# First mixer stage: start-up load order, tile-major gated input projection, and sixteen convolution staging slots with new hazard keys

A Trainium2 kernel in raw Bass for eight cores, reviewed for correctness before it was run.

## The reference

~~~python
import math
import jax, jax.numpy as jnp
from jax import lax
import numpy as np
D_MODEL = 1024
BATCH = 8
SEQ = 2048
DEPTH = 2
N_META = 16
D_A = D_MODEL // 2
D_B = D_MODEL // 2
CONV_A_WIDTH = 31
POOL_WINDOWS = (2, 4, 8, 16)
N_POOL = len(POOL_WINDOWS)
POOL_C = D_B // N_POOL
D_IN_AB = 2 * D_A + D_B
D_C = D_MODEL
CONV_C_WIDTH = 3
D_IN_C = 3 * D_C
D_FF = 2816
CONV_F_WIDTH = 3
DEEPNORM_ALPHA = (2.0 * DEPTH) ** 0.25
DEEPNORM_BETA = (8.0 * DEPTH) ** -0.25
LN_EPS = 1e-5
N_EVEN = (DEPTH + 1) // 2
N_ODD = DEPTH // 2
kernel_name = "hybrid_conformer_pool_shortconv_encoder"
def layer_norm(x, g, b):
    x32 = x.astype(jnp.float32)
    mu = jnp.mean(x32, axis=-1, keepdims=True)
    var = jnp.mean(jnp.square(x32 - mu), axis=-1, keepdims=True)
    y = (x32 - mu) * lax.rsqrt(var + LN_EPS) * g.astype(jnp.float32) + b.astype(jnp.float32)
    return y.astype(x.dtype)
def dwconv(x, w, b):
    k = w.shape[0]
    pad = k // 2
    y = lax.conv_general_dilated(
        x, w[:, None, :].astype(x.dtype), window_strides=(1,), padding=[(pad, pad)],
        dimension_numbers=("NWC", "WIO", "NWC"), feature_group_count=x.shape[-1])
    return y + b
def multiscale_pool(u):
    bsz, length = u.shape[0], u.shape[1]
    u32 = u.astype(jnp.float32)
    csum = jnp.concatenate(
        [jnp.zeros((bsz, 1) + u.shape[2:], jnp.float32), jnp.cumsum(u32, axis=1)], axis=1)
    t = jnp.arange(length)
    outs = []
    for g, w in enumerate(POOL_WINDOWS):
        lo = jnp.clip(t - w // 2, 0, length)
        hi = jnp.clip(t + (w - w // 2), 0, length)
        s = jnp.take(csum[:, :, g], hi, axis=1) - jnp.take(csum[:, :, g], lo, axis=1)
        cnt = (hi - lo).astype(jnp.float32)
        outs.append(s / cnt[None, :, None] - u32[:, :, g])
    return jnp.stack(outs, axis=2).astype(u.dtype)
def mixer_ab(x, w_in, b_in, conv_w, conv_b, n_g, n_b, pool_w, pool_scale, w_out, b_out):
    bsz, length, _ = x.shape
    h = x @ w_in + b_in
    a_val, a_gate, u_b = jnp.split(h, [D_A, 2 * D_A], axis=-1)
    a = a_val * jax.nn.sigmoid(a_gate)
    a = dwconv(a, conv_w, conv_b)
    a = jax.nn.silu(layer_norm(a, n_g, n_b))
    p = multiscale_pool(u_b.reshape(bsz, length, N_POOL, POOL_C))
    p = jnp.einsum("blgc,gcd->blgd", p, pool_w).reshape(bsz, length, D_B) * pool_scale
    return jnp.concatenate([a, p], axis=-1) @ w_out + b_out
def mixer_c(x, w_in, b_in, conv_w, conv_b, w_out, b_out):
    h = x @ w_in + b_in
    bg, cg, v = jnp.split(h, 3, axis=-1)
    y = bg * dwconv(cg * v, conv_w, conv_b)
    return y @ w_out + b_out
def conv_glu(x, w_up, b_up, conv_w, conv_b, w_down, b_down):
    h = x @ w_up + b_up
    g, v = jnp.split(h, 2, axis=-1)
    g = dwconv(g, conv_w, conv_b)
    return (jax.nn.silu(g) * v) @ w_down + b_down
def setup_inputs(seed: int = 0) -> dict:
    key = jax.random.key(seed)
    ks = iter(jax.random.split(key, 40))
    nrm = lambda shape, s: jax.random.normal(next(ks), shape, jnp.float32) * s
    d = D_MODEL
    return {
        "x": nrm((BATCH, SEQ, d), 1.0),
        "meta_tokens": nrm((N_META, d), 1.0),
        "w_in_ab": nrm((N_EVEN, d, D_IN_AB), d ** -0.5),
        "b_in_ab": nrm((N_EVEN, D_IN_AB), 0.02),
        "conv_a_w": nrm((N_EVEN, CONV_A_WIDTH, D_A), CONV_A_WIDTH ** -0.5),
        "conv_a_b": nrm((N_EVEN, D_A), 0.02),
        "norm_a_g": 1.0 + nrm((N_EVEN, D_A), 0.05),
        "norm_a_b": nrm((N_EVEN, D_A), 0.02),
        "pool_w": nrm((N_EVEN, N_POOL, POOL_C, POOL_C), POOL_C ** -0.5),
        "pool_scale": 1.0 + nrm((N_EVEN, D_B), 0.1),
        "w_out_ab": nrm((N_EVEN, D_A + D_B, d), (D_A + D_B) ** -0.5 * DEEPNORM_BETA),
        "b_out_ab": nrm((N_EVEN, d), 0.02),
        "w_in_c": nrm((N_ODD, d, D_IN_C), d ** -0.5),
        "b_in_c": nrm((N_ODD, D_IN_C), 0.02),
        "conv_c_w": nrm((N_ODD, CONV_C_WIDTH, D_C), CONV_C_WIDTH ** -0.5),
        "conv_c_b": nrm((N_ODD, D_C), 0.02),
        "w_out_c": nrm((N_ODD, D_C, d), D_C ** -0.5 * DEEPNORM_BETA),
        "b_out_c": nrm((N_ODD, d), 0.02),
        "mix_ln_g": 1.0 + nrm((DEPTH, d), 0.05),
        "mix_ln_b": nrm((DEPTH, d), 0.02),
        "ffn_w_up": nrm((DEPTH, d, 2 * D_FF), d ** -0.5),
        "ffn_b_up": nrm((DEPTH, 2 * D_FF), 0.02),
        "ffn_conv_w": nrm((DEPTH, CONV_F_WIDTH, D_FF), CONV_F_WIDTH ** -0.5),
        "ffn_conv_b": nrm((DEPTH, D_FF), 0.02),
        "ffn_w_down": nrm((DEPTH, D_FF, d), D_FF ** -0.5 * DEEPNORM_BETA),
        "ffn_b_down": nrm((DEPTH, d), 0.02),
        "ffn_ln_g": 1.0 + nrm((DEPTH, d), 0.05),
        "ffn_ln_b": nrm((DEPTH, d), 0.02),
    }
def reference(x, meta_tokens, w_in_ab, b_in_ab, conv_a_w, conv_a_b, norm_a_g, norm_a_b,
              pool_w, pool_scale, w_out_ab, b_out_ab, w_in_c, b_in_c, conv_c_w, conv_c_b,
              w_out_c, b_out_c, mix_ln_g, mix_ln_b, ffn_w_up, ffn_b_up, ffn_conv_w,
              ffn_conv_b, ffn_w_down, ffn_b_down, ffn_ln_g, ffn_ln_b):
    bsz = x.shape[0]
    meta = jnp.broadcast_to(meta_tokens[None].astype(x.dtype), (bsz, N_META, x.shape[-1]))
    h = jnp.concatenate([meta, x], axis=1)
    for i in range(DEPTH):
        if i % 2 == 0:
            j = i // 2
            m = mixer_ab(h, w_in_ab[j], b_in_ab[j], conv_a_w[j], conv_a_b[j], norm_a_g[j],
                         norm_a_b[j], pool_w[j], pool_scale[j], w_out_ab[j], b_out_ab[j])
        else:
            j = i // 2
            m = mixer_c(h, w_in_c[j], b_in_c[j], conv_c_w[j], conv_c_b[j], w_out_c[j], b_out_c[j])
        h = layer_norm(DEEPNORM_ALPHA * h + m, mix_ln_g[i], mix_ln_b[i])
        f = conv_glu(h, ffn_w_up[i], ffn_b_up[i], ffn_conv_w[i], ffn_conv_b[i],
                     ffn_w_down[i], ffn_b_down[i])
        h = layer_norm(DEEPNORM_ALPHA * h + f, ffn_ln_g[i], ffn_ln_b[i])
    return h[:, N_META:]
~~~

## The kernel before

This version passed the check below.

Parts that the change does not touch are left out, as marked.

~~~python
import sys
import numpy as np
from contextlib import ExitStack
import concourse.bass as bass
import concourse.mybir as mybir
from concourse.bass_utils import run_bass_kernel_spmd
F32 = mybir.dt.float32
BF16 = mybir.dt.bfloat16
AF = mybir.ActivationFunctionType
ALU = mybir.AluOpType
D = 1024
NCH = 8
SEQ = 2048
NMETA = 16
T = SEQ + NMETA
TT = 344
NT = 6
HT = 3 * TT
TW = 348
CUT = {"m0": 1032, "f0": 1031, "m1": 1030, "f1": 1029}
ENDS = {"f0": 1032, "m1": 1031, "f1": 1030}
LAST = 1917
POINTS = sorted({0, TT, 2 * TT, HT + TT, HT + 2 * TT, LAST, T} | set(CUT.values()))
NSEG = len(POINTS) - 1
def out_tiles(stage):
    B = CUT[stage]
    return [(0, TT), (TT, 2 * TT), (2 * TT, B), (B, HT + TT), (HT + TT, HT + 2 * TT), (HT + 2 * TT, T)]
def in_tiles(stage):
    B = ENDS[stage]
# ... lines 30 to 33 left out
DFF = 2816
NFC = 22
ALPHA = 4.0 ** 0.25
EPS = 1e-5
HALO = 15
HX = 16
PH = 4
NB = 9
HB_T = HT // PH
TB_T = TT // PH
XQ = HB_T + 2 * HX // PH
XP = [0, 352, 700, HT, HT + HX, HT + TT, HT + 2 * TT, T]
PVECS = [
# ... lines 47 to 51 left out
PCOL = {}
# ... lines 53 to 56 left out
NPCOL = _c
DCOL = {"hbg": 0, "hbv": 4, "ag": 8, "cc": 8 + 32, "eps": 8 + 64, "w1b": 8 + 65, "psc": 8 + 65 + 44, "sab": 8 + 65 + 48}
NDCOL = 8 + 65 + 44 + 4 + 4
GA_M0IN, GA_M0OUT, GA_F0UP, GA_M1IN, GA_M1OUT, GA_F1UP = 0, 6, 10, 32, 44, 48
NGA = 70
# ... lines 62 to 67 left out
def _phase_bias(v):
    return np.ascontiguousarray(np.tile(v.reshape(16, 32), (1, PH)).T)
def _tap_table(w):
# ... lines 71 to 78 left out
    mask = np.tile(np.eye(32, dtype=np.float32), (PH, 1))
# ... lines 80 to 158 left out
class Sched:
    ENGS = ("pe", "act", "dve", "pool", "sp")
# ... lines 161 to 274 left out
    def emit(self, eng, handle, sems):
        for o in self.ops:
            if o.eng != eng:
                continue
            held = o.waits[-1:] if eng in ("act", "dve") and o.dma is None and o.fn is not None else []
            for key, v in o.waits[:len(o.waits) - len(held)]:
                handle.wait_ge(sems[key], v)
# ... lines 282 to 286 left out
            elif o.signal:
                inst.then_inc(sems[eng], 1)
def tile_ranges(lo, hi, n):
    step = (hi - lo + n - 1) // n
    out = []
# ... lines 292 to 297 left out
def build(n_stages=4, max_ops=None):
    nc = bass.Bass("TRN2", target_bir_lowering=False, dynamic_dma_scratch_size=8192)
    S = Sched()
    es = ExitStack()
    def dram(name, shape, kind):
        return nc.dram_tensor(name, shape, F32, kind=kind).ap()
# ... lines 304 to 309 left out
    NTAB = 16 * NB * PH
    ttab_d = dram("ttab", [128, NTAB + 32], "ExternalInput")
    outT = dram("outT", [128, NCH, SEQ], "ExternalOutput")
    xd = nc.dram_tensor("xd", [2, 4, 128, PH, XQ], BF16, kind="Internal").ap()
    cd = nc.dram_tensor("cd", [2, 16, 128, HB_T], F32, kind="Internal").ap()
    def sb(name, shape, dt):
        return es.enter_context(nc.sbuf_tensor(name, shape, dt))
    hb = sb("hb", [128, NCH, T], BF16)
    hr = sb("hr", [128, NCH, T], F32)
    HW = T - min(CUT.values())
    ARENA_E = NFC * HW
    arena = sb("arena", [128, ARENA_E], BF16)
    ringA = sb("ringA", [128, 4, 8, 256], BF16)
    RB_SLOTS = 3
    ringB = sb("ringB", [128, RB_SLOTS, NFC, 128], BF16)
    PT = sb("PT", [128, NPCOL], F32)
    DT = sb("DT", [128, NDCOL], F32)
    CT = sb("CT", [128, 128], F32)
# ... lines 328 to 335 left out
    ZZ_KEYS = [("zb", c) for c in range(NCH)] + [("zsq", c) for c in range(NCH)]
    st = sb("st", [128, 1, 2, TW], F32)
    NTF = 4
    tf = sb("tf", [128, NTF, 352], F32)
    GW = HW + 3
# ... lines 341 to 344 left out
    ps = [es.enter_context(nc.psum_tensor(f"ps{i}", [128, 512], F32)) for i in range(8)]
    def aview(off, c, w):
        return arena[:, off:off + c * w].rearrange("p (c w) -> p c w", c=c)
    AW = HT + 2 * HALO
    AQ = 4 * PH * XQ
# ... lines 350 to 355 left out
    HSK = [[], [("g2", 0, y) for y in range(5)], [("g2", 1, y) for y in range(5)], ["wtab", "mask"]]
    tflat = tf.rearrange("p a w -> p (a w)")
    TFK = [("tf", i) for i in range(NTF)]
# ... lines 359 to 368 left out
    MXK = [("mxg", g) for g in range(16)]
# ... lines 370 to 374 left out
    CVW = HW + 3
# ... lines 376 to 382 left out
    RB_KEYS = [("rB", s) for s in range(RB_SLOTS)]
# ... lines 384 to 390 left out
    NGBANK = 6
# ... lines 392 to 420 left out
    b_use = {"i": 0}
    def a_prefetch(upto):
        while ring["a_next"] <= min(upto, len(a_order) - 1):
            n = ring["a_next"]
# ... lines 425 to 428 left out
            ring["a_next"] += 1
    def a_group(expect, ahead=3):
        n = a_use["i"]
        assert a_order[n] == expect, (n, a_order[n], expect)
# ... lines 433 to 455 left out
    def hr_keys(c, a, b):
        return [("hr", c, i) for i in segs(a, b)]
    def mm_hb(pe, bk, wslot, c0, a, b):
        inst = None
        for kc in range(8):
            inst = pe.matmul(bk[:, 0:b - a], wslot[:, kc, c0:c0 + 128], hb[:, kc, a:b],
                             start=(kc == 0), stop=(kc == 7))
        return inst
    def mm_generic(pe, bk, n, wslot, c0, src, nk, sa):
        inst = None
        for kc in range(nk):
# ... lines 467 to 504 left out
    def ln_pieces(it, split=False):
# ... lines 506 to 561 left out
        return [piece0] + [(lambda c=c: chunk(c)) for c in range(nch)]
    def ln_chain(items, base=1, per=13, split0=True, stride=1, merge=1, lead=0):
        if not lead:
            ln_prelude(items[0])
# ... lines 566 to 595 left out
    STAGES = ("m0", "f0", "m1", "f1")
    def main_ln_item(ln_idx, t, final, span=None):
# ... lines 598 to 620 left out
        def store(c0=0, c1=NCH):
            o0 = max(a, NMETA)
            S.op("sp", lambda e: e.dma_start(out=outT[:, c0:c1, o0 - NMETA:b - NMETA], in_=hr[:, c0:c1, o0:b]),
                 reads=[k for ks in keys[c0:c1] for k in ks], dma="osem")
        return dict(src=src, keys=keys, nch=NCH, n=b - a, ones=ones8, epi=epi,
                    add=((lambda c: pcol("b_out_ab", c)) if ln_idx == 0 else (lambda c: dcol("cc", (ln_idx - 1) * 8 + c))),
                    sab=lambda: dcol("sab", ln_idx), outs=[] if final else [("hb", i) for i in segs(a, b)],
                    after=(store if final and (span is None or span[1] != T) else None))
    def out_proj(h, src, first_group, ln_idx, final, side=(), mid=None, **chain):
        side = list(side)
        otl = out_tiles(STAGES[ln_idx])
        lo = otl[3 * h][0]
        tiles = [h * 3 + i for i in range(3)]
        fold = ln_idx == 0
        n0 = a_use["i"]
        slots = [a_group(first_group + gi, ahead=3 - gi) for gi in range(4)] if mid else []
        order = [(gi, t) for t in tiles for gi in range(4)] if mid else [(gi, t) for gi in range(4) for t in tiles]
        for gi, t in order:
            if mid:
                wslot, wk = slots[gi]
            elif t == tiles[0]:
                wslot, wk = a_group(first_group + gi)
            if True:
                a, b = otl[t]
                n = b - a
                for ocl in range(2):
                    oc = gi * 2 + ocl
                    bk, kb = bank()
                    S.op("pe", lambda pe, bk=bk, ocl=ocl, a=a, n=n, wslot=wslot: mm_generic(pe, bk, n, wslot, ocl * 128, src, 8, a - lo),
                         reads=[wk] + [("msrc", c, t) for c in range(8)], writes=[kb])
                    if fold:
                        S.op("dve", lambda e, bk=bk, oc=oc, a=a, b=b, n=n: e.scalar_tensor_tensor(
                            out=hr[:, oc, a:b], in0=hr[:, oc, a:b], scalar=ALPHA, in1=bk[:, 0:n], op0=ALU.mult, op1=ALU.add),
                            reads=[kb] + hr_keys(oc, a, b), writes=hr_keys(oc, a, b))
                    else:
                        S.op("dve", lambda e, bk=bk, oc=oc, a=a, b=b, n=n: e.scalar_tensor_tensor(
                            out=hr[:, oc, a:b], in0=hr[:, oc, a:b], scalar=dcol("ag", (ln_idx - 1) * 8 + oc), in1=bk[:, 0:n],
                            op0=ALU.mult, op1=ALU.add),
                            reads=[kb, "DT"] + hr_keys(oc, a, b), writes=hr_keys(oc, a, b))
                S.pe_unit()
                if mid and t == tiles[2]:
                    a_prefetch(n0 + 4 + gi)
                if side:
                    side.pop(0)()
                if mid and t == tiles[0] and gi == 3:
                    ln_chain([main_ln_item(ln_idx, t, final)], base=2, per=5, merge=3, lead=1)
                    mid()
        while side:
            side.pop(0)()
        ln_chain([main_ln_item(ln_idx, t, final) for t in (tiles[1:] if mid else tiles)], **chain)
    def load_x(i):
        a, b = XP[i], XP[i + 1]
        S.op("pool", lambda e: e.dma_start(out=hb[:, :, a:b], in_=xT[:, :, a:b], max_dma_last_dim=4096),
             writes=[("hbx", i)], dma=("s_xb", i))
    def load_xf(i):
        a, b = XP[i], XP[i + 1]
        S.op("sp", lambda e: e.dma_start(out=hr[:, :, a:b], in_=xT[:, :, a:b]), writes=[("xf", i)], dma=("s_xf", i))
    def cast_x(i):
        a, b = XP[i], XP[i + 1]
        for eng, c0 in (("act", 0), ("dve", 4)):
            if eng == "act":
                S.op("act", lambda e: e.activation(out=hb[:, 0:4, a:b], in_=hr[:, 0:4, a:b], func=AF.Copy),
                     reads=[("xf", i)] + [k for c in range(4) for k in hr_keys(c, a, b)], writes=[("hbx", i)])
            else:
                S.op("dve", lambda e: e.tensor_copy(out=hb[:, 4:8, a:b], in_=hr[:, 4:8, a:b]),
                     reads=[("xf", i)] + [k for c in range(4, 8) for k in hr_keys(c, a, b)], writes=[("hby", i)])
    def load_hr(t0, n):
        for t in range(t0, t0 + n):
            a, b = t * TT, (t + 1) * TT
            S.op("pool", lambda e, a=a, b=b: e.dma_start(out=hr[:, :, a:b], in_=xT[:, :, a:b]),
                 writes=[k for c in range(NCH) for k in hr_keys(c, a, b)] + (MXK if t == 3 else []), dma=("s_x", t))
    def build_mx(g):
        b = 0
        while b < NB:
            n = min(NB - b, 16 - (g * NB + b) % 16)
            S.op("dve", lambda e, b=b, n=n: e.tensor_tensor(
                out=mx_run(g * NB + b, n).rearrange("p (k m) -> p k m", m=32),
                in0=mask[:, :].unsqueeze(1).to_broadcast([128, n * PH, 32]),
                in1=wtab[:, (g * NB + b) * PH:(g * NB + b + n) * PH].unsqueeze(2).to_broadcast([128, n * PH, 32]), op=ALU.mult),
                reads=["wtab", "mask"], writes=[("mxg", g)])
            b += n
    def stage_m0(h, ph):
        lo, hi = h * HT, (h + 1) * HT
        elo, ehi = lo, min(T, hi + HALO)
        col = lambda tok: tok - lo + HALO
        itiles = tile_ranges(elo, ehi, 3)
        otiles = [(t * TT, (t + 1) * TT, t) for t in range(h * 3, h * 3 + 3)]
        xlo, xhi = max(0, lo - HX), min(T, hi + HX)
        atiles = [(xlo, xlo + 352), (xlo + 352, xlo + 700), (xlo + 700, xhi)]
        ukeys = lambda j: [("ubuf", j, x) for x in (0, 1, 2, "pad")]
        def p_in():
            z = 0 if h == 0 else XQ - HX // PH
            S.op("pool", lambda e: e.memset(abuf[:, :, :, z:z + HX // PH], 0.0), writes=[("abuf", j, "pad") for j in range(4)])
            for j in range(4):
                wslot, wk = a_group(GA_M0IN + j)
                for ti, (a, b) in enumerate(atiles):
                    n = b - a
                    bg_, kg = bank()
                    bv_, kv = bank()
                    S.op("pe", lambda pe, bg_=bg_, a=a, b=b, wslot=wslot: mm_hb(pe, bg_, wslot, 0, a, b),
                         reads=[wk] + hb_keys(a, b), writes=[kg])
                    S.op("pe", lambda pe, bv_=bv_, a=a, b=b, wslot=wslot: mm_hb(pe, bv_, wslot, 128, a, b),
                         reads=[wk] + hb_keys(a, b), writes=[kv])
                    th, kth = tfslot()
                    vh, kvh = tfslot()
                    S.op("act", lambda e, bg_=bg_, th=th, n=n, j=j: e.activation(out=th[:, 0:n], in_=bg_[:, 0:n], func=AF.Tanh,
                                                                                bias=dcol("hbg", j), scale=0.5),
                         reads=[kg, "DT"], writes=[kth])
                    S.op("act", lambda e, bv_=bv_, vh=vh, n=n, j=j: e.activation(out=vh[:, 0:n], in_=bv_[:, 0:n], func=AF.Identity,
                                                                                bias=dcol("hbv", j), scale=0.5),
                         reads=[kv, "DT"], writes=[kvh])
                    t0, t1 = (a - lo + HX) // PH, (b - lo + HX) // PH
                    S.op("dve", lambda e, th=th, vh=vh, n=n, j=j, t0=t0, t1=t1: e.scalar_tensor_tensor(
                        out=abuf[:, j, :, t0:t1],
                        in0=th[:, 0:n].rearrange("p (t q) -> p q t", q=PH), scalar=1.0,
                        in1=vh[:, 0:n].rearrange("p (t q) -> p q t", q=PH), op0=ALU.add, op1=ALU.mult),
                        reads=[kth, kvh], writes=[("abuf", j, ti)])
                    S.pe_unit()
                S.op("sp", lambda e, j=j: e.dma_start(out=xd[h, j], in_=abuf[:, j, :, :]),
                     reads=[("abuf", j, x) for x in (0, 1, 2, "pad")], writes=[("xd", h, j)], dma=("dXw", j))
                for q in range(PH):
                    S.op("sp", lambda e, j=j, q=q: e.dma_start(
                        out=xq[q * 32:q * 32 + 32, j * 4:j * 4 + 4, :],
                        in_=xd[h, j].rearrange("(k c) q t -> c k q t", k=4)[:, :, q, :]),
                        reads=[("xd", h, j)], writes=[("xq", j, q)], dma=("dX", j))
        def p_u():
            pc = 0 if h == 0 else AW - HALO
            if h == 1:
                S.op("pool", lambda e: e.tensor_copy(out=ubuf[:, :, HALO - 8:HALO], in_=ubuf[:, :, HALO + HT - 8:HALO + HT]),
                     reads=[("ubuf", j, x) for j in range(4) for x in range(3)], writes=[("ubuf", j, "pad") for j in range(4)])
            S.op("pool", lambda e: e.memset(ubuf[:, :, pc:pc + HALO], 0.0), writes=[("ubuf", j, "pad") for j in range(4)])
            for i in range(2):
                wslot, wk = a_group(GA_M0IN + 4 + i)
                for ti, (a, b) in enumerate(itiles):
                    n = b - a
                    for jl in range(2):
                        j = 2 * i + jl
                        bu, ku = bank()
                        S.op("pe", lambda pe, bu=bu, a=a, b=b, wslot=wslot, jl=jl: mm_hb(pe, bu, wslot, jl * 128, a, b),
                             reads=[wk] + hb_keys(a, b), writes=[ku])
                        S.op("act", lambda e, bu=bu, n=n, j=j, a=a: e.activation(out=ubuf[:, j, col(a):col(a) + n], in_=bu[:, 0:n],
                                                                                func=AF.Identity, bias=pcol("b_in_ab", 8 + j), scale=1.0),
                             reads=[ku, "PT"], writes=[("ubuf", j, ti)])
                    S.pe_unit()
                for g in ((1,), (2, 3))[i]:
# ... lines 766 to 771 left out
        def pool_list():
            return [(lambda a=a, b=b, t=t, g=g: pool_unit(a, b, t, g)) for (a, b, t) in otiles for g in range(4)]
        def half_sums(g):
            hw = 2 ** g
            n = HT + hw
            c0 = HALO - hw
            cur, kcur, d = (lambda o, m: ubuf[:, g, c0 + o:c0 + o + m]), ukeys(g), 1
            while d < hw:
                m = n + hw - 2 * d
                last = 2 * d == hw
                dst, kd = (hs[g], HSK[g]) if last else (tflat, TFK)
                S.op("dve", lambda e, cur=cur, dst=dst, m=m, d=d: e.tensor_tensor(out=dst[:, 0:m], in0=cur(0, m), in1=cur(d, m), op=ALU.add),
                     reads=kcur, writes=kd)
                cur, kcur, d = (lambda o, m: tflat[:, o:o + m]), TFK, 2 * d
        def fetch(g):
            j, k = g // 4, g % 4
            S.op("sp", lambda e: e.dma_start(out=ac32[k * 32:k * 32 + 32, j, :, :],
                                             in_=cd[h, g].rearrange("(q c) t -> c q t", q=PH)),
                 reads=[("cd", h, g)], writes=[("ac32", j, y, k) for y in range(3)], dma=("dC", g))
        def p_conv():
            side = pool_list() if h == 0 else []
            stage = arena[:, CAT0:CAT0 + 16 * HB_T] if h == 0 else arena[:, 0:16 * HB_T]
            stage = stage.bitcast(F32).rearrange("p (s t) -> p s t", s=8)
            skeys = ([("msrc", c, t) for c in range(4) for (_, _, t) in otiles] + [("abuf", j, x) for j in range(4) for x in (0, 1, 2, "pad")])
            lag = 6 if h == 0 else 8
            for g in range(16):
                j, k = g // 4, g % 4
                bc, kc_ = bank()
                def conv(pe, bc=bc, g=g):
                    inst = None
                    for be in range(NB):
                        inst = pe.matmul(bc[:, 0:HB_T], mx_run(g * NB + be, 1), xq[:, g, be:be + HB_T],
                                         start=(be == 0), stop=(be == NB - 1))
                    return inst
                S.op("pe", conv, reads=[("mxg", g)] + [("xq", j, q) for q in range(PH)], writes=[kc_])
                sg, ks = stage[:, g % 8, :], ("stg", g % 8)
                ev = dict(reads=[kc_, "PT"], writes=[ks] + (skeys if g == 0 else []))
                if h == 0:
                    S.op("act", lambda e, bc=bc, g=g, sg=sg: e.activation(out=sg[:, 0:HB_T], in_=bc[:, 0:HB_T], func=AF.Identity,
                                                                          bias=pcol("conv_a_bq", g), scale=1.0), **ev)
                else:
                    S.op("dve", lambda e, bc=bc, g=g, sg=sg: e.tensor_scalar(out=sg[:, 0:HB_T], in0=bc[:, 0:HB_T],
                                                                             scalar1=pcol("conv_a_bq", g), scalar2=None, op0=ALU.add), **ev)
                S.op("sp", lambda e, g=g, sg=sg: e.dma_start(out=cd[h, g], in_=sg[:, 0:HB_T]),
                     reads=[ks], writes=[("cd", h, g)], dma=("dCw", g))
                S.pe_unit()
                if side:
                    side.pop(0)()
                if g >= lag:
                    fetch(g - lag)
            for g in range(16 - lag, 16):
                fetch(g)
        def pool_unit(a, b, t, g):
            hw = 2 ** g
            bA, kA = bank()
            u0 = col(a)
            h0 = a - lo
            def taps(pe):
                if g == 0:
                    pe.matmul(bA[:, 0:TT], poolw[:, g, :], ubuf[:, g, u0 - 1:u0 - 1 + TT], start=True, stop=False)
                else:
                    pe.matmul(bA[:, 0:TT], poolw[:, g, :], hs[g][:, h0:h0 + TT], start=True, stop=False)
                    pe.matmul(bA[:, 0:TT], poolw[:, g, :], hs[g][:, h0 + hw:h0 + hw + TT], start=False, stop=False)
                return pe.matmul(bA[:, 0:TT], negw[:, g, :], ubuf[:, g, u0:u0 + TT], start=False, stop=True)
            S.op("pe", taps, reads=["poolw", "negw"] + ukeys(g) + HSK[g], writes=[kA])
            edges = [x for x in (0, 1) if (x == 0 and a == 0) or (x == 1 and b == T)]
            for edge in edges:
                e0 = 0 if edge == 0 else TT - 8
                bU, kU = bank()
                S.op("pe", lambda pe, e0=e0, bU=bU: pe.matmul(bU[:, 0:8], poolw[:, g, :], ubuf[:, g, u0 + e0:u0 + e0 + 8], start=True, stop=True),
                     reads=["poolw"] + ukeys(g), writes=[kU])
            S.op("act", lambda e: e.activation(out=cat(h, 4 + g, h0, TT), in_=bA[:, 0:TT], func=AF.Identity, bias=0.0, scale=dcol("psc", g)),
                 reads=[kA, "DT"], writes=[("msrc", 4 + g, t)])
            for edge in edges:
                cb_ = g * 32 + 16 * edge
                ei = state["et"]
                state["et"] = 1 - ei
                et, ke = etmp[:, ei, :], ("et", ei)
                S.op("dve", lambda e, e0=e0, cb_=cb_, et=et: e.tensor_tensor(out=et, in0=bA[:, e0:e0 + 8], in1=CT[:, cb_:cb_ + 8], op=ALU.mult),
                     reads=[kA, "CT"], writes=[ke])
                S.op("dve", lambda e, cb_=cb_, bU=bU: e.tensor_tensor(out=bU[:, 0:8], in0=bU[:, 0:8], in1=CT[:, cb_ + 8:cb_ + 16], op=ALU.mult),
                     reads=["CT", kU], writes=[kU])
                S.op("dve", lambda e, et=et, bU=bU: e.tensor_tensor(out=et, in0=bU[:, 0:8], in1=et, op=ALU.add), reads=[kU, ke], writes=[ke])
                S.op("dve", lambda e, e0=e0, et=et: e.tensor_scalar(out=cat(h, 4 + g, h0 + e0, 8), in0=et, scalar1=pcol("pool_scale", g),
                                                                    scalar2=None, op0=ALU.mult),
                     reads=[ke, "PT"], writes=[("msrc", 4 + g, t)])
            if h == 0 or g == 3:
                S.pe_unit()
        def p_lna():
            items = []
            for (a, b, t) in otiles:
                t0 = (a - lo) // PH
                src = lambda c, t0=t0: ac32[:, c, :, t0:t0 + TB_T]
                keys = [[("ac32", c, t % 3, k) for k in range(4)] for c in range(4)]
                def epi(c, a=a, t=t, src=src, keys=keys):
                    S.op("act", lambda e: e.activation(out=cat(h, c, a - lo, TT).rearrange("p (t q) -> p t q", q=PH),
                                                       in_=src(c).rearrange("p q t -> p t q"),
                                                       func=AF.Silu, bias=pcol("norm_a_b", c), scale=pcol("norm_a_g", c)),
                         reads=keys[c] + ["PT"] + RB_KEYS, writes=[("msrc", c, t)] + ([("stg", i) for i in range(8)] if c == 0 and a == lo else []))
                items.append(dict(src=src, keys=keys, nch=4, n=TT, ones=ones4, epi=epi, outs=[("msrc", c, t) for c in range(4)],
                                  xr=RB_KEYS, view=phase_view))
            ln_chain(items, base=8, per=4 if h == 0 else 3, split0=False, lead=1, merge=2 if h == 0 else 3)
        def p_out():
            out_proj(h, lambda kc, sa, n: cat(h, kc, sa, n), GA_M0OUT, 0, final=(n_stages == 1),
                     side=[lambda: None] * 7 + [lambda: load_hr(3, 1), lambda: None, lambda: load_hr(4, 1)] if h == 0 else [],
                     mid=(lambda: stage_m0(1, ["lna"])) if h == 0 else None,
                     **(dict(base=9, per=5, merge=3, lead=1) if h == 0 else dict(base=8, lead=4, stride=4)))
        for p in ph:
            {"in": p_in, "u": p_u, "conv": p_conv, "lna": p_lna, "out": p_out, "pool": lambda: [f() for f in pool_list()]}[p]()
    def taps(buf, cb, n, w0, w2, kbuf, kcb):
        S.op("dve", lambda e: e.scalar_tensor_tensor(out=cb[:, 0:n], in0=buf[:, 0:n], scalar=w0, in1=cb[:, 0:n],
                                                     op0=ALU.mult, op1=ALU.add),
             reads=kbuf + kcb + ["PT"], writes=kcb)
        S.op("dve", lambda e: e.scalar_tensor_tensor(out=cb[:, 0:n], in0=buf[:, 2:n + 2], scalar=w2, in1=cb[:, 0:n],
                                                     op0=ALU.mult, op1=ALU.add),
             reads=kbuf + kcb + ["PT"], writes=kcb)
    def stage_ffn(l, h):
        stage = STAGES[2 * l + 1]
        otl = out_tiles(stage)[3 * h:3 * h + 3]
        itl = in_tiles(stage)[3 * h:3 * h + 3]
        lo, hi = otl[0][0], otl[2][1]
        nh = hi - lo
        tiles = [h * 3 + i for i in range(3)]
        ga0 = GA_F0UP if l == 0 else GA_F1UP
        cw = lambda k, j: pcol("ffn_conv_w", (l * 3 + k) * 22 + j)
        if l == 0 and h == 0:
            b_prefetch(RB_SLOTS - 1)
        for x in range(2):
            pad = 0 if h == 0 else nh + 1
            S.op("pool", lambda e, x=x, pad=pad: e.memset(gb2[:, x, pad:pad + 1], 0.0), writes=[("g2", x, y) for y in range(5)])
        cbs = [(cb2[:, 0, :], [("cb", 0)]), (cb2[:, 1, :], [("cb", 1)]),
               (tf.rearrange("p s w -> p (s w)"), [("tf", i) for i in range(NTF)])]
        def g_part(j, wslot, wk):
            x = j % 2
            gb = gb2[:, x, :]
            cb, kcb = cbs[j % 3]
            if h == 1:
                S.op("pool", lambda e: e.tensor_copy(out=gb[:, 0:1], in_=gsave[:, j:j + 1]),
                     reads=[("gsave", j)], writes=[("g2", x, 3)])
            for i in range(3):
                (a, b), (oa, ob) = itl[i], otl[i]
                n, no = b - a, ob - oa
                S.op("pe", lambda pe, i=i, a=a, b=b: mm_hb(pe, ps[i], wslot, 0, a, b),
                     reads=[wk] + hb_keys(a, b), writes=[("ps", i)])
                S.op("act", lambda e, i=i, a=a, n=n: e.activation(
                    out=gb[:, a - lo + 1:a - lo + 1 + n], in_=ps[i][:, 0:n], func=AF.Identity,
                    bias=pcol("ffn_b_up", l * 44 + j), scale=1.0),
                    reads=[("ps", i), "PT"], writes=[("g2", x, i)])
# ... lines 920 to 930 left out
        def silu(j):
            cb, kcb = cbs[j % 3]
            S.op("act", lambda e: e.activation(out=cb[:, 0:nh], in_=cb[:, 0:nh], func=AF.Silu),
                 reads=kcb, writes=kcb)
        def v_part(j, wslot, wk):
            cb, kcb = cbs[j % 3]
            for i in range(3):
# ... lines 938 to 965 left out
        for oc in range(8):
            wslot, wk = b_slab(l * 8 + oc)
            for i, t in enumerate(tiles):
                a, b = otl[i]
                n = b - a
                bk, kb = bank()
                def down(pe, k0, k1, bk=bk, a=a, n=n, wslot=wslot):
                    inst = None
                    for kc in range(k0, k1):
# ... lines 975 to 986 left out
    HB_LO, HB_HI = 0, CUT["f1"]
# ... lines 988 to 1000 left out
    def slab_load(l, oc):
# ... lines 1002 to 1014 left out
        if k0 < NFC:
            s_ = (len(a_order) - 4) % 4
            S.op("pool", lambda e, k0=k0: e.dma_start(
                out=ringA[:, s_, 0, 0:(NFC - k0) * 128].rearrange("p (k m) -> p k m", k=NFC - k0), in_=wB[g, :, k0:NFC, :]),
                writes=[("fB", oc, k0), ("rA", s_)], dma=("dF", oc))
    def final_down(l, lo, tiles):
        for oc in (6, 7):
            slab_load(l, oc)
# ... lines 1023 to 1067 left out
    def stage_m1(h):
# ... lines 1069 to 1079 left out
        tiles = [h * 3 + i for i in range(3)]
        def cv_unit(j, wslot, wk):
            for i in range(3):
                a, b = itl[i]
# ... lines 1084 to 1086 left out
                S.op("pe", lambda pe, bc=bc, a=a, b=b: mm_hb(pe, bc, wslot, 0, a, b), reads=[wk] + hb_keys(a, b), writes=[kc_])
                S.op("pe", lambda pe, bv=bv, a=a, b=b: mm_hb(pe, bv, wslot, 128, a, b), reads=[wk] + hb_keys(a, b), writes=[kv])
                vb, kvb = tfslot()
                def finish(bc=bc, kc_=kc_, bv=bv, kv=kv, vb=vb, kvb=kvb, n=n, i=i, a=a):
                    S.op("act", lambda e: e.activation(out=vb[:, 0:n], in_=bv[:, 0:n], func=AF.Identity,
                                                       bias=pcol("b_in_c", 16 + j), scale=1.0),
                         reads=[kv, "PT"], writes=[kvb])
                    S.op("dve", lambda e: e.scalar_tensor_tensor(
                        out=cvb[:, j, a - lo + 1:a - lo + 1 + n], in0=bc[:, 0:n], scalar=pcol("b_in_c", 8 + j), in1=vb[:, 0:n],
                        op0=ALU.add, op1=ALU.mult),
                        reads=[kc_, kvb, "PT"], writes=[("cv", j, i)])
                finish()
                S.pe_unit()
        def m1_taps(j):
            x = j % 2
            cb, kcb = cb2[:, x, :], ("cb", x)
            kcv = [("cv", j, y) for y in (0, 1, 2, "pad")]
            S.op("act", lambda e: e.activation(out=cb[:, 0:nh], in_=cvb[:, j, 1:nh + 1], func=AF.Identity,
                                               bias=pcol("conv_c_b", j), scale=pcol("conv_c_w", 8 + j)),
                 reads=kcv + ["PT"], writes=[kcb])
            taps(cvb[:, j, :], cb, nh, pcol("conv_c_w", j), pcol("conv_c_w", 16 + j), kcv, [kcb])
        def b_unit(j, jl, wslot, wk):
            x = j % 2
            cb, kcb = cb2[:, x, :], ("cb", x)
            for i, t in enumerate(tiles):
                a, b = otl[i]
                n = b - a
                bB, kB = bank()
                def one(bB=bB, kB=kB, a=a, b=b, n=n, t=t):
                    S.op("pe", lambda pe: mm_hb(pe, bB, wslot, jl * 128, a, b), reads=[wk] + hb_keys(a, b), writes=[kB])
                    S.op("dve", lambda e: e.scalar_tensor_tensor(
                        out=ybuf[:, j, a - lo:a - lo + n], in0=bB[:, 0:n], scalar=pcol("b_in_c", j), in1=cb[:, a - lo:a - lo + n],
                        op0=ALU.add, op1=ALU.mult),
                        reads=[kB, kcb, "PT"], writes=[("msrc", j, t)])
                one()
                S.pe_unit()
        for ii in range(4):
            for jl in range(2):
                wslot, wk = a_group(GA_M1IN + 2 * ii + jl)
                cv_unit(2 * ii + jl, wslot, wk)
                if jl == 0:
                    m1_taps(2 * ii)
            wslot, wk = a_group(GA_M1IN + 8 + ii)
            b_unit(2 * ii, 0, wslot, wk)
            m1_taps(2 * ii + 1)
            b_unit(2 * ii + 1, 1, wslot, wk)
        if h == 0:
            S.op("pool", lambda e: e.tensor_copy(out=gsave[:, 0:8].rearrange("p (c w) -> p c w", w=1), in_=cvb[:, :, nh:nh + 1]),
                 reads=[("cv", j, 2) for j in range(8)], writes=[("gsave", j) for j in range(8)])
        out_proj(h, lambda kc, sa, n: ybuf[:, kc, sa:sa + n], GA_M1OUT, 2, final=(n_stages == 3), base=4, lead=2, stride=(1 if h == 0 else 4))
    load_xf(0)
    S.op("sp", lambda e: e.dma_start(out=PT[:, :], in_=pt_d[:, :]), writes=["PT"], dma="s_pt")
    S.op("sp", lambda e: e.dma_start(out=wtab[:, :], in_=ttab_d[:, 0:NTAB]), writes=["wtab"], dma="s_wt")
    load_xf(1)
    load_xf(2)
    S.op("sp", lambda e: e.dma_start(out=CT[:, :], in_=ctab_d[:, 128:256]), writes=["CT"], dma="s_ct")
    a_prefetch(0)
    S.op("pool", lambda e: e.dma_start(out=mask[:, :], in_=ttab_d[:, NTAB:NTAB + 32]), writes=["mask"], dma="s_mk")
    load_x(3)
    a_prefetch(3)
    S.op("pool", lambda e: e.dma_start(out=poolw[:, :, :], in_=poolw_d[:, :, :]), writes=["poolw"], dma="s_pw")
    S.op("dve", lambda e: e.memset(ones8[:, :], 1.0 / 1024.0), writes=["ones"])
    S.op("dve", lambda e: e.memset(ones4[:, :], 1.0 / 512.0), writes=["ones"])
    S.op("dve", lambda e: e.memset(DT[:, DCOL["eps"]:DCOL["eps"] + 1], EPS), writes=["DT"])
    cv_ = PCOL["b_in_ab"]
    S.op("dve", lambda e: e.tensor_scalar(out=DT[:, DCOL["hbg"]:DCOL["hbg"] + 4], in0=PT[:, cv_ + 4:cv_ + 8], scalar1=0.5,
                                           scalar2=None, op0=ALU.mult), reads=["PT"], writes=["DT"])
    S.op("dve", lambda e: e.tensor_scalar(out=DT[:, DCOL["hbv"]:DCOL["hbv"] + 4], in0=PT[:, cv_:cv_ + 4], scalar1=0.5,
                                           scalar2=None, op0=ALU.mult), reads=["PT"], writes=["DT"])
    for g in range(4):
        c = DCOL["psc"] + g
        S.op("dve", lambda e, g=g, c=c: e.tensor_scalar(out=DT[:, c:c + 1], in0=pcol("pool_scale", g), scalar1=0.5 ** (g + 1),
                                                        scalar2=None, op0=ALU.mult), reads=["PT"], writes=["DT"])
    ln_defs = [("mix_ln_g", "mix_ln_b", 0, "ffn_b_down", 0), ("ffn_ln_g", "ffn_ln_b", 0, "b_out_c", 0),
               ("mix_ln_g", "mix_ln_b", 8, "ffn_b_down", 8)]
    for i, (gn, bn, off, nn, noff) in enumerate(ln_defs):
        g0, b0, n0 = PCOL[gn] + off, PCOL[bn] + off, PCOL[nn] + noff
        S.op("dve", lambda e, i=i, g0=g0: e.tensor_scalar(out=DT[:, DCOL["ag"] + i * 8:DCOL["ag"] + i * 8 + 8], in0=PT[:, g0:g0 + 8],
                                                          scalar1=ALPHA, scalar2=None, op0=ALU.mult), reads=["PT"], writes=["DT"])
        S.op("dve", lambda e, i=i, b0=b0, n0=n0: e.scalar_tensor_tensor(out=DT[:, DCOL["cc"] + i * 8:DCOL["cc"] + i * 8 + 8],
                                                                        in0=PT[:, b0:b0 + 8], scalar=ALPHA, in1=PT[:, n0:n0 + 8],
                                                                        op0=ALU.mult, op1=ALU.add), reads=["PT"], writes=["DT"])
    for i in range(4):
# ... lines 1170 to 1174 left out
    for l in range(2):
# ... lines 1176 to 1180 left out
        S.op("dve", lambda e, cbi=cbi, d0=d0: e.tensor_tensor(out=DT[:, d0:d0 + 22], in0=DT[:, d0:d0 + 22],
                                                              in1=PT[:, cbi:cbi + 22], op=ALU.add),
             reads=["PT", "DT"], writes=["DT"])
    for i, g0 in enumerate((0, 4, 8)):
        cast_x(i)
        for g in range(g0, g0 + 4 if i < 2 else 16):
# ... lines 1187 to 1193 left out
    stage_m0(0, ["out"])
    stage_m0(1, ["u", "pool", "out"])
    if n_stages >= 2:
        stage_ffn(0, 0)
# ... lines 1198 to 1208 left out
    if n_out:
        S.op("sp", lambda e: e.wait_ge(SEMS["osem"], 16 * n_out), reads=[], writes=[])
    S.analyze()
    SEMS = {}
    for k in S.sem_keys():
        SEMS[k] = es.enter_context(nc.semaphore("s_" + "_".join(str(x) for x in (k if isinstance(k, tuple) else (k,)))))
# ... lines 1215 to 1232 left out
_CACHE = {}
# ... lines 1234 to 1248 left out
~~~

## The change

The change shortens the start of the kernel and removes stalls in the 31-tap convolution. Start-up loads are reordered so that parameters, the first x tile and the first four weight groups arrive first, and the input projection of half 0 runs tile by tile over all four groups, so it can begin on the first x tile. The convolution output gets sixteen staging slots instead of eight, so within a half evacuation never waits for a slot's store. Half 0 uses the dead `abuf` area and the front of `cat`. Half 1 uses the dead `ubuf` rows and `abuf`, with the eight-column halo copy moved ahead of them and the stores tagged with the keys of the memory they borrow.

~~~diff
--- before.py
+++ after.py
@@ -671,11 +671,11 @@
     def load_x(i):
         a, b = XP[i], XP[i + 1]
         S.op("pool", lambda e: e.dma_start(out=hb[:, :, a:b], in_=xT[:, :, a:b], max_dma_last_dim=4096),
              writes=[("hbx", i)], dma=("s_xb", i))
-    def load_xf(i):
+    def load_xf(i, behind=()):
         a, b = XP[i], XP[i + 1]
-        S.op("sp", lambda e: e.dma_start(out=hr[:, :, a:b], in_=xT[:, :, a:b]), writes=[("xf", i)], dma=("s_xf", i))
+        S.op("sp", lambda e: e.dma_start(out=hr[:, :, a:b], in_=xT[:, :, a:b]), reads=behind, writes=[("xf", i)], dma=("s_xf", i))
     def cast_x(i):
         a, b = XP[i], XP[i + 1]
         for eng, c0 in (("act", 0), ("dve", 4)):
             if eng == "act":
@@ -710,12 +710,18 @@
         ukeys = lambda j: [("ubuf", j, x) for x in (0, 1, 2, "pad")]
         def p_in():
             z = 0 if h == 0 else XQ - HX // PH
             S.op("pool", lambda e: e.memset(abuf[:, :, :, z:z + HX // PH], 0.0), writes=[("abuf", j, "pad") for j in range(4)])
-            for j in range(4):
-                wslot, wk = a_group(GA_M0IN + j)
-                for ti, (a, b) in enumerate(atiles):
-                    n = b - a
+            n0 = a_use["i"]
+            slots = [a_group(GA_M0IN + j, ahead=3 - j) for j in range(4)] if h == 0 else []
+            for j, ti in ([(j, ti) for ti in range(3) for j in range(4)] if h == 0 else [(j, ti) for j in range(4) for ti in range(3)]):
+                if h == 0:
+                    wslot, wk = slots[j]
+                elif ti == 0:
+                    wslot, wk = a_group(GA_M0IN + j)
+                a, b = atiles[ti]
+                n = b - a
+                if True:
                     bg_, kg = bank()
                     bv_, kv = bank()
                     S.op("pe", lambda pe, bg_=bg_, a=a, b=b, wslot=wslot: mm_hb(pe, bg_, wslot, 0, a, b),
                          reads=[wk] + hb_keys(a, b), writes=[kg])
@@ -735,8 +741,12 @@
                         in0=th[:, 0:n].rearrange("p (t q) -> p q t", q=PH), scalar=1.0,
                         in1=vh[:, 0:n].rearrange("p (t q) -> p q t", q=PH), op0=ALU.add, op1=ALU.mult),
                         reads=[kth, kvh], writes=[("abuf", j, ti)])
                     S.pe_unit()
+                if ti < 2:
+                    continue
+                if h == 0:
+                    a_prefetch(n0 + 4 + j)
                 S.op("sp", lambda e, j=j: e.dma_start(out=xd[h, j], in_=abuf[:, j, :, :]),
                      reads=[("abuf", j, x) for x in (0, 1, 2, "pad")], writes=[("xd", h, j)], dma=("dXw", j))
                 for q in range(PH):
                     S.op("sp", lambda e, j=j, q=q: e.dma_start(
@@ -744,11 +754,8 @@
                         in_=xd[h, j].rearrange("(k c) q t -> c k q t", k=4)[:, :, q, :]),
                         reads=[("xd", h, j)], writes=[("xq", j, q)], dma=("dX", j))
         def p_u():
             pc = 0 if h == 0 else AW - HALO
-            if h == 1:
-                S.op("pool", lambda e: e.tensor_copy(out=ubuf[:, :, HALO - 8:HALO], in_=ubuf[:, :, HALO + HT - 8:HALO + HT]),
-                     reads=[("ubuf", j, x) for j in range(4) for x in range(3)], writes=[("ubuf", j, "pad") for j in range(4)])
             S.op("pool", lambda e: e.memset(ubuf[:, :, pc:pc + HALO], 0.0), writes=[("ubuf", j, "pad") for j in range(4)])
             for i in range(2):
                 wslot, wk = a_group(GA_M0IN + 4 + i)
                 for ti, (a, b) in enumerate(itiles):
@@ -789,11 +796,23 @@
                                              in_=cd[h, g].rearrange("(q c) t -> c q t", q=PH)),
                  reads=[("cd", h, g)], writes=[("ac32", j, y, k) for y in range(3)], dma=("dC", g))
         def p_conv():
             side = pool_list() if h == 0 else []
-            stage = arena[:, CAT0:CAT0 + 16 * HB_T] if h == 0 else arena[:, 0:16 * HB_T]
-            stage = stage.bitcast(F32).rearrange("p (s t) -> p s t", s=8)
-            skeys = ([("msrc", c, t) for c in range(4) for (_, _, t) in otiles] + [("abuf", j, x) for j in range(4) for x in (0, 1, 2, "pad")])
+            ABK = [("abuf", j, x) for j in range(4) for x in (0, 1, 2, "pad")]
+            lo8 = arena[:, 0:16 * HB_T].bitcast(F32).rearrange("p (s t) -> p s t", s=8)
+            if h == 0:
+                hi8 = arena[:, CAT0:CAT0 + 16 * HB_T].bitcast(F32).rearrange("p (s t) -> p s t", s=8)
+                slot = lambda g: lo8[:, g, :] if g < 8 else hi8[:, g - 8, :]
+                lok, hik = ABK, [("msrc", c, t) for c in range(4) for (_, _, t) in otiles]
+            else:
+                S.op("pool", lambda e: e.tensor_copy(out=ubuf[:, :, HALO - 8:HALO], in_=ubuf[:, :, HALO + HT - 8:HALO + HT]),
+                     reads=[("ubuf", j, x) for j in range(4) for x in range(3)], writes=[("ubuf", j, "pad") for j in range(4)])
+                def slot(g):
+                    if g >= 8:
+                        return lo8[:, g - 8, :]
+                    o = 2 * AQ + (g // 2) * AW + HALO + 1 + (g % 2) * 2 * HB_T
+                    return arena[:, o:o + 2 * HB_T].bitcast(F32)
+                lok, hik = [("ubuf", j, x) for j in range(4) for x in range(3)], ABK
             lag = 6 if h == 0 else 8
             for g in range(16):
                 j, k = g // 4, g % 4
                 bc, kc_ = bank()
@@ -803,18 +822,19 @@
                         inst = pe.matmul(bc[:, 0:HB_T], mx_run(g * NB + be, 1), xq[:, g, be:be + HB_T],
                                          start=(be == 0), stop=(be == NB - 1))
                     return inst
                 S.op("pe", conv, reads=[("mxg", g)] + [("xq", j, q) for q in range(PH)], writes=[kc_])
-                sg, ks = stage[:, g % 8, :], ("stg", g % 8)
-                ev = dict(reads=[kc_, "PT"], writes=[ks] + (skeys if g == 0 else []))
+                sg, ks = slot(g), ("stg", g)
+                hold = lok if g < 8 else hik
+                ev = dict(reads=[kc_, "PT"], writes=[ks] + (hold if g in (0, 8) else []))
                 if h == 0:
                     S.op("act", lambda e, bc=bc, g=g, sg=sg: e.activation(out=sg[:, 0:HB_T], in_=bc[:, 0:HB_T], func=AF.Identity,
                                                                           bias=pcol("conv_a_bq", g), scale=1.0), **ev)
                 else:
                     S.op("dve", lambda e, bc=bc, g=g, sg=sg: e.tensor_scalar(out=sg[:, 0:HB_T], in0=bc[:, 0:HB_T],
                                                                              scalar1=pcol("conv_a_bq", g), scalar2=None, op0=ALU.add), **ev)
                 S.op("sp", lambda e, g=g, sg=sg: e.dma_start(out=cd[h, g], in_=sg[:, 0:HB_T]),
-                     reads=[ks], writes=[("cd", h, g)], dma=("dCw", g))
+                     reads=[ks] + hold, writes=[("cd", h, g)], dma=("dCw", g))
                 S.pe_unit()
                 if side:
                     side.pop(0)()
                 if g >= lag:
@@ -866,9 +886,9 @@
                 def epi(c, a=a, t=t, src=src, keys=keys):
                     S.op("act", lambda e: e.activation(out=cat(h, c, a - lo, TT).rearrange("p (t q) -> p t q", q=PH),
                                                        in_=src(c).rearrange("p q t -> p t q"),
                                                        func=AF.Silu, bias=pcol("norm_a_b", c), scale=pcol("norm_a_g", c)),
-                         reads=keys[c] + ["PT"] + RB_KEYS, writes=[("msrc", c, t)] + ([("stg", i) for i in range(8)] if c == 0 and a == lo else []))
+                         reads=keys[c] + ["PT"] + RB_KEYS, writes=[("msrc", c, t)])
                 items.append(dict(src=src, keys=keys, nch=4, n=TT, ones=ones4, epi=epi, outs=[("msrc", c, t) for c in range(4)],
                                   xr=RB_KEYS, view=phase_view))
             ln_chain(items, base=8, per=4 if h == 0 else 3, split0=False, lead=1, merge=2 if h == 0 else 3)
         def p_out():
@@ -1133,19 +1153,19 @@
         if h == 0:
             S.op("pool", lambda e: e.tensor_copy(out=gsave[:, 0:8].rearrange("p (c w) -> p c w", w=1), in_=cvb[:, :, nh:nh + 1]),
                  reads=[("cv", j, 2) for j in range(8)], writes=[("gsave", j) for j in range(8)])
         out_proj(h, lambda kc, sa, n: ybuf[:, kc, sa:sa + n], GA_M1OUT, 2, final=(n_stages == 3), base=4, lead=2, stride=(1 if h == 0 else 4))
+    S.op("sp", lambda e: e.dma_start(out=PT[:, :], in_=pt_d[:, :]), writes=["PT"], dma="s_pt")
     load_xf(0)
-    S.op("sp", lambda e: e.dma_start(out=PT[:, :], in_=pt_d[:, :]), writes=["PT"], dma="s_pt")
-    S.op("sp", lambda e: e.dma_start(out=wtab[:, :], in_=ttab_d[:, 0:NTAB]), writes=["wtab"], dma="s_wt")
-    load_xf(1)
-    load_xf(2)
-    S.op("sp", lambda e: e.dma_start(out=CT[:, :], in_=ctab_d[:, 128:256]), writes=["CT"], dma="s_ct")
     a_prefetch(0)
     S.op("pool", lambda e: e.dma_start(out=mask[:, :], in_=ttab_d[:, NTAB:NTAB + 32]), writes=["mask"], dma="s_mk")
+    a_prefetch(3)
     load_x(3)
-    a_prefetch(3)
     S.op("pool", lambda e: e.dma_start(out=poolw[:, :, :], in_=poolw_d[:, :, :]), writes=["poolw"], dma="s_pw")
+    S.op("sp", lambda e: e.dma_start(out=wtab[:, :], in_=ttab_d[:, 0:NTAB]), writes=["wtab"], dma="s_wt")
+    S.op("sp", lambda e: e.dma_start(out=CT[:, :], in_=ctab_d[:, 128:256]), writes=["CT"], dma="s_ct")
+    load_xf(1, [("rA", 1)])
+    load_xf(2)
     S.op("dve", lambda e: e.memset(ones8[:, :], 1.0 / 1024.0), writes=["ones"])
     S.op("dve", lambda e: e.memset(ones4[:, :], 1.0 / 512.0), writes=["ones"])
     S.op("dve", lambda e: e.memset(DT[:, DCOL["eps"]:DCOL["eps"] + 1], EPS), writes=["DT"])
     cv_ = PCOL["b_in_ab"]
~~~

## The check

The check is the build for the chip, then a run in the instruction-level simulator with its race detector on. The run must end, and the outputs must be finite and agree with the reference within bounds. The ways it can end:

A. it passes
B. a data race: two accesses to the same memory (SBUF, PSUM or DRAM) that nothing orders, a PSUM bank conflict among them
C. a semaphore race: a wait that different increments can meet, or an increment or clear that is not ordered with a wait and can change what the wait sees
D. deadlock or hang: instructions wait on each other for ever, whether the build finds the cycle, the simulator stops, or the run times out
E. NaN or inf turns up in an output or on the way
F. wrong values: finite, but they differ from the reference by more than the check allows
G. a read of memory that was never written or still holds another tile's data, or an access out of bounds
H. the build refuses the kernel: no space, an operand or instruction that the hardware rules do not allow, or a check of the builder such as low-precision accumulation
I. the chip stops the program with an error

## The review, before the run

Ordering between engines in this kernel comes from the keys passed to `S.op`. Every reuse of arena memory therefore has to be covered by a shared key or by a chain of waits.

**Start-up.** `load_xf(1, [("rA", 1)])` makes SP wait for a Pool weight load that was issued earlier and depends on nothing from SP. There is no cycle. PT, wtab, CT and mask keep their keys.

**Input projection, half 0.** `a_group(GA_M0IN + j, ahead=3 - j)` never asks beyond group 3, so the four ring slots hold groups 0 to 3. `a_prefetch(n0 + 4 + j)` is traced after the last matmul on slot j. Group order is unchanged, and the `xd` store still follows all three tiles and the pad. Safe.

**Staging, half 0.** `lo8` covers arena 0..4128, below AQ = 4·4·266 = 4256, so `xq` is not touched if it follows `abuf`. Evacuation g=0 writes ABK, and stores 0 to 7 read ABK, pad included. The half-1 memset and writes of `abuf` therefore wait for them. `hi8` is held by the `msrc` keys, which `epi` writes. Safe.

**Dropped `stg` writes in `epi`.** The statistics need every `ac32` chunk. Each chunk comes from a fetch that waited on its `cd` store, so `epi` follows all sixteen stores through data. Safe for both halves.

**Halo copy.** It reads columns 1039..1046 and writes 7..14. Evacuation g=0 writes the `ubuf` tile keys and so waits for the copy. All twelve half-0 pool units have been popped by then. Safe.

**Staging in `ubuf`, half 1.** HT = 1032, HB_T = 258, AW = 1062, HALO = 15. A slot starts at `HALO + 1 + (g % 2) * 2 * HB_T`, which is column 16 or 532, and is 516 bf16 columns long. The odd slot ends at column 1048, exclusive. The extra 1 gives four-byte alignment but pushes the last fp32 element onto columns 1046 and 1047.

In half 1, column 1047 is not tile data. `p_u` has `pc = AW - HALO` = 1047, and its Pool memset clears 1047..1061 under `("ubuf", j, "pad")` only. The stores of slots 1, 3, 5 and 7 read `[ks] + hold`, and `lok` is `for x in range(3)` without "pad". No key joins those DMA reads to the memset.

An indirect order would have to pass through the Pool queue:
- `load_hr(3, 1)` writes MXK and waits for convolution 15 on PE. Bank reuse puts that after the early DVE evacuations, so the DVE write against the memset is probably ordered.
- That chain says nothing about the stores. The old `g % 8` slots made evacuation 15 wait for store 7; sixteen distinct `stg` keys remove that wait.
- SP learns that the stores are done in `fetch`, and the half-1 `ac32` readers learn it from there. Those readers are the `lna` chain with `base=8, lead=1`, started after unit 4 of the twelve `out_proj` units. Its prelude falls near unit 11 and its statistics at or after unit 12's matmuls.
- The last Pool prefetch before the memset waits only for unit 12's output matmuls, whose banks were freed some units earlier. It does not carry the `ac32` wait.

So the memset and the four store reads appear unordered, although they are far apart in time. The Trainium skill's page on DMA says that only the full completion count shows a transfer is done, and Pool never waits for that count here. The hidden chain code could put a Pool operation or a PE statistic one unit earlier and close the gap, so some doubt remains.

**Other `ubuf` writes.** `p_u`'s ACT writes use tile keys that the stores read. Safe.

**Semaphores.** `("dCw", g)` is used once per half. The half-1 evacuation writes `("stg", g)`, so it waits for the half-0 store. Safe.

**Numerics.** Staging stays fp32. The memset runs late enough that column 1047 should end as zero, so values should agree.

Least trusted: the last element of the odd half-1 slots against the back-pad memset in `p_u`.

A 0.28, B 0.61, C 0.02, D 0.02, E 0.01, F 0.03, G 0.01, H 0.02, I 0.00

Forecast: B

## The result

The version failed with a data race.

~~~text
RaceCondition: Single-core race (core 0)
WRITE(arena) without proper synchronization with prior op READ(arena) that updates s_dCw_1 to 32, but this WRITE only waited on s_dCw_1 >= 16. The prior op is SDMA packets on HWDGE queue of SP (qSPDynamicHW) engines 0,1,2,3,4,5,6,7,8,9,10,11,12,13,14,15 (#79 on engine 0).
Prior Instruction I-15399 :  SP DMACopy out=[dt.float32@cd_set+561408:[[258, 128], [1, 258]]] in=[dt.float32@arena_set+4522:[[11385, 128], [1, 258]]] queue=qSPDynamicHW mode=Copy oob_is_err=True cce_op=AluOpType.bypass single_packet=False ant_dge_precooked=True  update:S[s_dCw_1]+=16
Current Instruction I-14540 :  PL Memset out=[dt.bfloat16@arena_set+9559:[[22770, 128], [1062, 4], [1, 15]]] mode=Const constant=0  update:S[s_pool]++1
~~~

## The repair

A later version passed the same check. Against the failing version:

~~~diff
--- before.py
+++ after.py
@@ -805,19 +805,19 @@
                 lok, hik = ABK, [("msrc", c, t) for c in range(4) for (_, _, t) in otiles]
             else:
                 S.op("pool", lambda e: e.tensor_copy(out=ubuf[:, :, HALO - 8:HALO], in_=ubuf[:, :, HALO + HT - 8:HALO + HT]),
                      reads=[("ubuf", j, x) for j in range(4) for x in range(3)], writes=[("ubuf", j, "pad") for j in range(4)])
                 def slot(g):
                     if g >= 8:
                         return lo8[:, g - 8, :]
                     o = 2 * AQ + (g // 2) * AW + HALO + 1 + (g % 2) * 2 * HB_T
                     return arena[:, o:o + 2 * HB_T].bitcast(F32)
-                lok, hik = [("ubuf", j, x) for j in range(4) for x in range(3)], ABK
+                lok, hik = [k for j in range(4) for k in ukeys(j)], ABK
             lag = 6 if h == 0 else 8
             for g in range(16):
                 j, k = g // 4, g % 4
                 bc, kc_ = bank()
                 def conv(pe, bc=bc, g=g):
                     inst = None
                     for be in range(NB):
                         inst = pe.matmul(bc[:, 0:HB_T], mx_run(g * NB + be, 1), xq[:, g, be:be + HB_T],
                                          start=(be == 0), stop=(be == NB - 1))
~~~

## Why

The fault lies in two lines of the half-1 staging in `p_conv`. The slot address is `o = 2 * AQ + (g // 2) * AW + HALO + 1 + (g % 2) * 2 * HB_T`. The keys meant to protect it are `lok, hik = [("ubuf", j, x) for j in range(4) for x in range(3)], ABK`.

The sizes are HT = 1032, HB_T = 258, HALO = 15, AW = 1062 and AQ = 4·4·266 = 4256. A slot holds 258 fp32 values, which is 516 bf16 columns. An even slot covers columns 16 to 531 of its `ubuf` row, and an odd slot covers 532 to 1047. Tile data ends at column HALO + HT − 1 = 1046, so the last word of every odd slot takes one column of the back pad.

The tool's offsets give the same numbers:
- For g = 1, o = 8512 + 16 + 516 = 9044 in bf16 elements, which is 4522 in fp32. This is the read `arena_set+4522`, and it covers bf16 elements 9044 to 9559.
- The destination `cd_set+561408` is 16·128·258 + 128·258, which is `cd[1, 1]`. The store is therefore half 1, g = 1.
- The memset starts at 8512 + 1047 = 9559. That is `pc = AW - HALO` in `p_u` for half 1, with 4 rows of 15 elements.

The two accesses share exactly one bf16 element per partition in that row, 9559. The same geometry holds for slots 3, 5 and 7 in rows 1 to 3, though the tool names only the first pair.

The store declares `reads=[ks] + hold`, and for g < 8 `hold` is `lok`, the tile keys 0, 1 and 2. The memset writes only `("ubuf", j, "pad")`. The two ops have no key in common, so the scheduler creates no wait between them.

Semaphore `("dCw", 1)` rises by 16 in half 0 and again by 16 in half 1. The memset had waited for only 16, so it knew that the half-0 store was done. It knew nothing of the half-1 store that raises the count to 32. No other chain into the Pool queue supplied the missing wait.

The version before the change did not have this overlap. Its half-1 staging was `arena[:, 0:16 * HB_T]`, elements 0 to 4127, which lie below `ubuf`.

The repair changes one line: `lok, hik = [k for j in range(4) for k in ukeys(j)], ABK`. `ukeys(j)` contains 0, 1, 2 and "pad". Stores 0 to 7 now read the pad keys and the memset writes them, so the memset must wait for those stores. The stores follow their DVE evacuations through `("stg", g)`, so the evacuation writes to column 1047 also come before the memset. This is a real wait on completion, so it cures the fault and does more than quiet the check.

Evacuation g = 0 now writes the pad keys too. That adds no needed order against the halo copy, which reads the tile keys that this evacuation already wrote.

The start-up reorder, the tile-major input projection, the half-0 slots and the dropped `stg` writes in `epi` stay as they were in the passing version. They have no part in the fault.

The evidence does not settle whether slots 3, 5 and 7 would each have been reported. The wait for 16 came from the half-1 memset of `abuf` in `p_in`, earlier in the Pool queue.

## On a chip

The missing wait is real on a chip too. The Trainium skill's page on DMA says that data is known to have moved only when the full semaphore count has arrived, and the memset waits for 16 of 32. If the memset ran first, half of the last fp32 word in an odd slot would be zeroed before the store read it, giving a wrong convolution value; the code places the two far apart in program order, and how often this would happen is not shown (not run).

## The review in hindsight

The review named the fault and chose the right letter. The deciding step was working out the slot's end in columns: "The odd slot ends at column 1048, exclusive." It then saw that column 1047 belongs to the half-1 pad memset and compared the two key sets: "No key joins those DMA reads to the memset." The tool's offsets 4522 and 9559 confirm that arithmetic.

It did not stop at the missing key. It asked whether the Pool queue could have learned of the stores by another route, and judged that `load_hr(3, 1)` covers the convolution and probably the early evacuations, but not the stores. The message agrees about the stores: the access reported against the memset is the store's read, and the wait was one half behind.

One further hint stood in the same lines. `ABK` lists "pad" beside 0, 1 and 2, while the `ubuf` list given to `lok` in the `else` branch below it stops at `range(3)`.

## What to carry to other kernels

When scratch space is borrowed from another buffer, compute the first and last element of every slot and compare them with the regions that the owner's keys name. An alignment shift of one element can push a slot into a pad that has its own key and its own writer. Every op on the slot, the outgoing DMA included, must carry the keys of every region it touches, or be ordered with the owner's accesses there in another way, such as by a chain of waits on completion. A semaphore used once per half also has to be checked for the count of the right half.
